# A change to a kernel

A Trainium2 kernel in raw Bass. Each change is traced through the code before it is run; then its result is given, and at the end why.

## The inputs

From the reference program:

~~~python
D_MODEL = 2048
BATCH = 1
SEQ = 256
DEPTH = 1
MOBA_HEADS = 8
MOBA_HEAD_DIM = 128
MOBA_WIDTH = MOBA_HEADS * MOBA_HEAD_DIM
MOBA_BLOCK = 256
MOBA_TOPK = 3
MOBA_Q_CHUNK = 64
PARTIAL_ROPE_DIM = MOBA_HEAD_DIM // 4
MLA_HEADS = 8
MLA_NOPE_DIM = 128
MLA_ROPE_DIM = 64
MLA_V_DIM = 128
MLA_Q_RANK = 512
MLA_KV_RANK = 256
MLA_WIDTH = MLA_HEADS * MLA_V_DIM
MLA_Q_BLOCK = 128
ROPE_THETA = 500000.0
D_FF = -(-8 * D_MODEL // (3 * 256)) * 256
EPS = 1e-6
N_BRANCHES = 2
IN_SIZES = (MOBA_WIDTH, MOBA_WIDTH, MOBA_WIDTH, MLA_Q_RANK, MLA_KV_RANK, MLA_ROPE_DIM, N_BRANCHES * D_MODEL)
IN_COLS = sum(IN_SIZES)
GLA_HEADS = 4
GLA_DK = 128
GLA_DV = 256
GLA_RANK = 16
GLA_TAU = 16.0
GLA_CHUNK = 64
DIFF_HEADS = 4
DIFF_DQK = 128
DIFF_DV = 2 * DIFF_DQK
Q_BLOCK = 128
D_FF_2 = 5632
CONV_W = 3
GLA_QK = GLA_HEADS * GLA_DK
GLA_V = GLA_HEADS * GLA_DV
DIFF_QK = DIFF_HEADS * 2 * DIFF_DQK
DIFF_V = DIFF_HEADS * DIFF_DV
MIX_WIDTH = GLA_V + DIFF_V
IN_COLS_2 = sum(IN_SPLITS)
def setup_inputs(seed=0):
    out = dict(first_inputs(seed))
    for name, value in second_inputs(seed + 1).items():
        if name != "x":
            out[name + "_2"] = value
    return out
def setup_inputs(seed=0):
    import zlib
    import numpy as np
    out = dict(_drawn_inputs(seed))
    spreads = {}
    factors = {'attn_norm': 5.311,
     'q_norm': 8.0,
     'kv_norm': 8.0,
     'b_alpha_2': 2.754,
     'lambda_q1_2': 8.0,
     'conv_b_2': 4.983,
     'ffn_norm': 8.0}
    for name, (base, spread) in spreads.items():
        noise = np.random.default_rng([zlib.crc32(name.encode()), seed]).standard_normal(out[name].shape)
        drawn = base * np.exp(spread * noise) if base else spread * noise
        out[name] = __import__('jax').numpy.asarray(drawn.astype(out[name].dtype))
    for name, factor in factors.items():
        out[name] = (out[name] * factor).astype(out[name].dtype)
    return out
~~~

## The kernel

This version passes the check below. Parts that the changes do not touch are left out, as marked.

~~~python
from contextlib import ExitStack
import numpy as np
import concourse.bass as bass
from concourse import mybir
F32 = mybir.dt.float32
F32R = mybir.dt.float32r
I32 = mybir.dt.int32
U16 = mybir.dt.uint16
ALU = mybir.AluOpType
ACT = mybir.ActivationFunctionType
AX = mybir.AxisListType
ds = bass.ds
P = 128
TT = 2
T = P * TT
W = 512
CK = 2
# ... lines 18 to 23 left out
KD = D // P
DT = D // W
DFF = 5632
KF = DFF // P
FT = DFF // W
# ... lines 29 to 43 left out
C2 = dict(gq=0, gk=512, gv=1024, gg=2048, ga=3072, dq=3088, dk=4112, dv=5136)
# ... lines 45 to 55 left out
LAMBDA_INIT = 0.2
A0, E0, H0, B0, R0, M0 = 0, 8192, 22528, 26624, 34816, 47104
END = 53200
# ... lines 59 to 65 stand in the diff
E_AGAIN = (7, 11)
E_FORMS = tuple(sorted(D_S2[:4] + E_AGAIN))
# ... lines 68 to 74 stand in the diff
    def __init__(self, no, run, stage, i, nk, forms, c0, g0, t0):
        self.no, self.run, self.stage, self.i, self.nk, self.forms = no, run, stage, i, nk, forms
        self.c0, self.g0, self.t0, self.par = c0, g0, t0, t0 % 2
        self.wide = stage in ("out", "ffn", "ffn2")
    def chunk(self, k, h):
        return self.c0 + 2 * k + h
    def set(self, k):
        return self.g0 + self.forms.index(k)
def places(runs):
    slots, prev, turn = [], [], []
    for order, (n, skips) in zip(PLACES, runs):
        at, start = 0, len(slots)
        for c in range(start, start + n):
            at += c in skips
            slot = order[at % 6]
            before = [b for b in range(start, c) if slots[b] == slot]
            prev.append(before[-1] if before else None)
# ... lines 92 to 137 left out
def two_blocks(nc, a, out):
    ctx = ExitStack()
    with ctx:
# ... lines 141 to 145 left out
        def at(name, word, shape, dt=F32):
            return nc.alloc_sbuf_tensor_at(name, [P] + shape, dt, offset=base + 4 * word)
        xa = [at("xa_hi", A0, [KD, T], F32R), at("xa_lo", A0 + 4096, [KD, T], F32R)]
        xb = [at("xb_hi", B0, [KD, T], F32R), at("xb_lo", B0 + 4096, [KD, T], F32R)]
# ... lines 150 to 155 left out
        xf = at("xf", f0, [3, 2, 4, P], F32R)
        xf_raw = at("xf_raw", f0, [3, 2, 4, P])
        xo = at("xo", M0 + 2048, [1, 2, 4, P], F32R)
        xo_raw = at("xo_raw", M0 + 2048, [1, 2, 4, P])
# ... lines 160 to 280 left out
        f_hi, f_lo, f_used = sem("f_hi"), sem("f_lo"), sem("f_used")
        t1_ok, t2_ok, t3_ok, t4_ok = sem("t1_ok"), sem("t2_ok"), sem("t3_ok"), sem("t4_ok")
        t_hi, t_lo, t_used = sem("t_hi"), sem("t_lo"), sem("t_used")
        xf_sum, xf_hi, xf_lo = sem("xf_sum"), sem("xf_hi"), sem("xf_lo")
# ... lines 285 to 369 left out
        order = [
            ("qkv", 6, KD, 0), ("gate0", 4, KD, 0), ("cq", 1, KD, 1), ("ckv", 1, KD, 1),
            ("uq", 3, 4, 0), ("ukv", 4, 2, 0),
            ("gate1", 4, KD, 0), ("branch", 8, 8, 4), ("out", 0, KD, 4), ("ffn", 0, KD, FT),
            ("down", 0, KF, 4), ("in2a", 2, KD, 0), ("ga", 1, CK, 0), ("in2b", NB, KD, 4),
            ("o2", 4, KD, 0), ("ffn2", 2 * F_FIRST, KD, FT), ("down2", 0, KF, 0)]
        n_chunk = n_tile = 0
        n_item = 0
        for name, tiles, k, items in order:
            PH[name] = (n_chunk, n_tile, n_item, k // CK)
            n_chunk += tiles * k // CK + (name == "ffn2")
            n_tile += tiles if name != "ga" else 0
            n_item += items
        SQ = dict(x=2, c=3, h=7, f=11, x2=13, m0=17, m1=18, x3=20, g0=23, g1=24)
# ... lines 384 to 390 left out
        for run, stages_of in enumerate((("out", "ffn", "down"), ("ffn2", "down2"))):
            tile0 = PH[stages_of[0]][1]
# ... lines 393 to 403 stand in the diff
        run_b, run_c = runs
        n_ffn = FT - F_FIRST
# ... lines 406 to 408 left out
        ffn_b = run_b[3:-2]
        d0, d1, e0, e1 = run_b[-2], run_b[-1], run_c[-2], run_c[-1]
        ends = [r[-1].chunk(r[-1].nk - 1, 1) + 1 for r in runs]
# ... lines 412 to 415 left out
        F_OLD2 = PH["ffn2"][0] + 2 * F_FIRST * KD // CK
        def last_in(slot, run=0):
            return max(c for c in range(ends[run]) if f_slot[c] == slot) + 1
        def old_use(p, c):
            start = (F_OLD, F_OLD2)[p.run]
            return max(n for n in range(start - RING, start) if n % RING // 2 == f_slot[c] % 2) + 1
        def evictions(run, par):
# ... lines 423 to 432 stand in the diff
            if p.wide:
                return tf[:, p.set(k) % 2], tf_raw[:, p.set(k) % 2]
# ... lines 435 to 442 left out
        def turns(item):
            i2, i3 = PH["ffn"][2], PH["down"][2]
            return item + 1 - (FT if item >= i3 else 0)
# ... lines 446 to 448 left out
        def needs(c, t):
            if c < RING:
                return HALVES.index((t, c // 2)) + 1
            return HALVES.index((1, c // 2)) + 1
# ... lines 453 to 455 left out
        def _(sp):
# ... lines 457 to 507 left out
            def turn_plane(m, h, t):
                sp.wait_ge(planes_ok, 2 * m + h + 1)
                if m:
                    sp.wait_ge(ff_out, m)
# ... lines 512 to 521 stand in the diff
                sp.wait_ge(planes2_ok[j], 2 * m + 2)
                sp.dma_start(tplanes2[j][:, h, :, t * P:(t + 1) * P], planes2[j][:, h, t, :], transpose=True)\
                    .then_inc(planes2_turned[j], 16)
            def beside_chunk2(p, k, h):
# ... lines 526 to 532 stand in the diff
                    for h in range(2):
                        c = p.chunk(k, h)
                        slot = f_slot[c]
# ... lines 536 to 539 left out
                        w, col = {"out": (w_out, (2 * p.i + h) * W), "ffn": ((w_gate, w_up)[h], p.i * W), "down": (w_down, (2 * p.i + h) * W),
                                  "ffn2": (w_f2, h * DFF + p.i * W), "down2": (w_fo2, (2 * p.i + h) * W)}[p.stage]
                        sp.dma_start(wf_raw[:, slot, 1, :, :], w[:, CK * k:CK * k + CK, col:col + W])\
                            .then_inc(f_in[slot], 16)
                        (beside_chunk2 if p.run else beside_chunk)(p, k, h)
# ... lines 545 to 563 left out
            couple("ffn2", w_f2, w_f2, 0, DFF, KD, F_FIRST)
# ... lines 565 to 574 left out
        def _(pe):
# ... lines 576 to 646 left out
            def plain(phase, k, x, n_pairs, sides=None, item=None):
                n0, t0, _, per = PH[phase]
# ... lines 649 to 656 left out
            def couple(phase, k, xs, n_pairs, hooks, sides=None, k0=(0, 0)):
                n0, t0, _, per = PH[phase]
# ... lines 659 to 757 left out
            n0, t0, _, per = PH["qkv"]
# ... lines 759 to 771 left out
            for c in range(per):
                for t in range(TT):
                    if c == 0 and t == 0:
                        continue
                    for h in {(1, 0): (2,), (1, 1): (3,), (2, 0): (4,), (2, 1): (5,),
                              (3, 0): (6,), (3, 1): (7,)}.get((c, t), ()):
# ... lines 778 to 787 left out
            tile(Count(n0), per, KD, xa, tiles_of(t0 + 1), (t0 + 1) % 2)
            with pe.Fori(1, 3) as i:
                for j in range(2):
                    tile(Count(n0, i, 2 * per), j * per, KD, xa, tiles_of(t0 + j, i, 2), (t0 + j) % 2)
            n0, t0, _, per = PH["gate0"]
            for j in range(4):
                tile(Count(n0), j * per, KD, xa, tiles_of(t0 + j), (t0 + j) % 2,
                     beside=lambda c, j=j: moba_steps(j * per + c))
            n0, t0, i0, per = PH["cq"]
            tile(Count(n0), 0, KD, xa, tiles_of(t0), t0 % 2, beside=lambda c: moba_steps(4 * per + c))
            n0, t0, _, per = PH["ckv"]
            tile(Count(n0), 0, KD, xa, tiles_of(t0), t0 % 2, width=W_CKV,
                 hook={4: lambda: turn(i0, stg, 0)})
            n0, t0, _, per = PH["uq"]
# ... lines 802 to 807 left out
            n0, t0, _, per = PH["ukv"]
# ... lines 809 to 823 left out
            n0, t0, _, per = PH["gate1"]
            for j in range(4):
# ... lines 826 to 831 left out
                tile(Count(n0), j * per, KD, xa, tiles_of(t0 + j), (t0 + j) % 2, beside=beside)
            i0 = PH["branch"][2]
            n0, t0, _, per = PH["branch"]
            for i in pairs(pe, DT):
                n = Count(n0, i, 2 * per)
                if isinstance(i, int):
                    pe.wait_ge(y_done, MH)
                    tile(n, 0, 8, xb, tiles_of(t0), t0 % 2, beside=lambda c: mla_steps(4 * KD // CK + c))
                    pe.wait_ge(y_done, 2 * MH)
                else:
                    tile(n, 0, 8, xb, tiles_of(t0, i, 2), t0 % 2)
                tile(n, per, 8, xb, tiles_of(t0 + 1, i, 2), (t0 + 1) % 2, k0=8,
                     hook=None if isinstance(i, int) else {0: lambda: turn(i + (i0 - 1), stg, 0)})
            i1, i2 = PH["out"][2], PH["ffn"][2]
# ... lines 846 to 851 left out
            def touch(p, name, begun):
# ... lines 853 to 855 left out
                first = p is runs[p.run][0]
                if name in ("c11", "c21") and not {"c11", "c21"} & (begun - {name}):
                    if first:
                        pe.wait_ge(acc_free[p.par], evictions(p.run, p.par))
                    else:
                        pe.wait_ge(tile_sum, 4 * p.no - 2)
                if name in ("c12", "c22") and not {"c12", "c22"} & (begun - {name}):
                    if first:
                        pe.wait_ge(acc_free[1 - p.par], evictions(p.run, 1 - p.par))
                    else:
                        pe.wait_ge(tile_sum, 4 * p.no)
                turned_out = FT if p.run and not p.wide else 0
# ... lines 868 to 879 left out
                return True
            def operand(p, kb, t):
                x = xa if p.stage == "out" else xb if p.wide else [ff_hi, ff_lo]
# ... lines 883 to 889 stand in the diff
                return [operand(p, 2 * k, 1)] + [[ef[:, D_S.index(k), j, f, :] for j in range(2)] for f in range(3)]
            def strassen(p, k, begun):
                ca, cb, g = p.chunk(k, 0), p.chunk(k, 1), p.set(k)
                end = k == p.forms[-1]
                late = "c11" not in begun
                sa, sb = f_slot[ca], f_slot[cb]
                b11, b21 = ([wf[:, sa, j, kk, :] for j in range(2)] for kk in range(2))
                t3, b22 = ([wf[:, sb, j, kk, :] for j in range(2)] for kk in range(2))
                tt = t_set(p, k)[0]
                t1, t2, t4 = ([tt[:, j, f, :] for j in range(2)] for f in range(3))
                (c11, c21), (c12, c22) = results_of(p)
                form = forms(p, k)
                a11, a12, a22 = operand(p, 2 * k, 0), operand(p, 2 * k + 1, 0), operand(p, 2 * k + 1, 1)
                pe.wait_ge(f_lo, ca + 1)
                product(bank_p1, a11, *b11, touch(p, "p1", begun), end)
                if not late:
# ... lines 906 to 912 stand in the diff
                    pe.wait_ge(ef_lo, len(D_S) * p.run + D_RUNS[p.run].index(k) + 1)
                product(bank_q7, form[FD], *t3, touch(p, "q7", begun), end)
                if not late:
                    product(c12, form[FG], *b22, False, False).then_inc(f_used, 1)
                pe.wait_ge(t_lo, g + 1)
                product(bank_q5, form[FE], *t1, touch(p, "q5", begun), end)
                product(bank_q6, form[FF_], *t2, touch(p, "q6", begun), end)
                if late:
                    product(c11, a12, *b21, touch(p, "c11", begun), False).then_inc(f_used, 1)
                    product(c12, form[FG], *b22, touch(p, "c12", begun), False).then_inc(f_used, 1)
                product(c21, a22, *t4, touch(p, "c21", begun), False).then_inc(t_used, 1)
            def plain_pair(p, k, begun, between=None):
                end = k == p.nk - 1
# ... lines 926 to 942 left out
            for p in run_b:
                begun = set()
                for k in range(p.nk):
# ... lines 946 to 950 left out
                    if p is out1 and k == p.nk - 1:
# ... lines 952 to 958 left out
                    if p is d0 and k % 2 == 0:
                        pe.wait_ge(side, i2 + k // 2 + 1)
                    if p is d1 and k == p.nk - 1:
# ... lines 962 to 964 left out
                    if k in p.forms:
                        strassen(p, k, begun)
# ... lines 967 to 969 left out
            n0, t0, _, per = PH["in2a"]
            pe.wait_ge(tile_sum, 4 * len(run_b) - 2)
            tile(Count(n0), 0, KD, xb, tiles_of(t0), t0 % 2, sides=i3,
                 hook={2: lambda: turn(i3 + 2, strip(2), 0), 3: lambda: turn(i3 + 3, strip(3), 1)})
            pe.wait_ge(tile_sum, 4 * len(run_b))
            tile(Count(n0), per, KD, xb, tiles_of(t0 + 1), (t0 + 1) % 2)
            n1 = PH["ga"][0]
            pe.wait_ge(lo_ready, n1 + 1)
            for kb in range(KD):
                o = misf[1][0:GR, 0:T]
                wh, wl = (x[:, n1 % RING, kb, 0:GR] for x in (hi_ga, lo_ga))
                nc.tensor.matmul(o, wh, xb[0][:, kb, :], start=kb == 0, stop=False)
                nc.tensor.matmul(o, wl, xb[0][:, kb, :], start=False, stop=False)
                last = nc.tensor.matmul(o, wh, xb[1][:, kb, :], start=False, stop=kb == KD - 1)
# ... lines 984 to 989 left out
            n0, t0, _, per = PH["in2b"]
# ... lines 991 to 1068 left out
            n0, t0, _, per = PH["o2"]
# ... lines 1070 to 1092 left out
            n0, t0, _, per = PH["ffn2"]
# ... lines 1094 to 1127 left out
        def _(act):
# ... lines 1129 to 1171 left out
            n0, t0, _, per = PH["qkv"]
# ... lines 1173 to 1240 left out
            def head_out(n, s, head0=MH):
                nc.scalar.activation(xb[0][:, head0 + 2 * n + s, :], misf[s][:, 0:T], ACT.Copy).then_inc(y_hi, 1)
# ... lines 1243 to 1248 left out
            n0, t0, _, per = PH["gate0"]
# ... lines 1250 to 1298 left out
            n0, t0, _, per = PH["gate1"]
# ... lines 1300 to 1330 left out
            def x_form_hi(stage, q):
                act.wait_ge(xf_sum, forms_due(stage, q))
# ... lines 1333 to 1342 left out
            def f_hi_of(p, k, h):
                c = p.chunk(k, h)
                act.wait_ge(f_in[f_slot[c]], 16 * f_turn[c])
                if f_prev[c] is None:
                    act.wait_ge(chunk_used, old_use(p, c))
                if k in p.forms and h == 1:
                    act.wait_ge(t3_ok, p.set(k) + 1)
                nc.scalar.activation(wf[:, f_slot[c], 0, :, :], wf_raw[:, f_slot[c], 1, :, :], ACT.Copy)\
                    .then_inc(f_hi, 1)
            def t_hi_of(p, k):
                tt, tr = t_set(p, k)
                act.wait_ge(t4_ok, p.set(k) + 1)
                nc.scalar.activation(tt[:, 0, :, :], tr[:, 1, :, :], ACT.Copy).then_inc(t_hi, 1)
# ... lines 1356 to 1372 left out
            def ff_split_hi(m, run=0):
                act.wait_ge(ff_out, FT * run + m + 1)
                act.wait_ge(ef_sum, len(D_S) * run + sum(k // 2 <= m for k in D_RUNS[run]))
                nc.scalar.activation(ff_hi[:, 4 * m:4 * m + 4, :], ff_raw[:, 4 * m:4 * m + 4, :], ACT.Copy)\
                    .then_inc(hi_side, 1)
                for q, k in enumerate(D_RUNS[run]):
                    if k // 2 == m:
                        dst, src = (ef4, ef4_raw) if run else (ef, ef_raw)
                        nc.scalar.activation(dst[:, q, 0, :, :], src[:, q, 1, :, :], ACT.Copy).then_inc(ef_hi, 1)
            def p1_copy(p):
                act.wait_ge(t_used, p.set(p.forms[-1]) + 1)
                if p.stage == "ffn2":
                    act.wait_ge(staged, stages(PH["ffn2"][2] + p.i - 1))
                elif p is e0:
                    act.wait_ge(ff_out, 2 * FT)
                elif p is e1:
                    act.wait_ge(tile_sum, 4 * (e0.no + 1))
                elif p in ffn_b:
                    act.wait_ge(staged, stages(i2 + p.i - 1))
                elif p in (out1, f0):
                    act.wait_ge(staged, stages(i1 + 2 * p.no - 2))
                elif p is d1:
                    act.wait_ge(staged, stages(i3 + 1))
                nc.scalar.activation(sums_of(p)[0][:, 0, :], misf[0][:, 0:W], ACT.Copy).then_inc(p1_out, 1)
            def first_chunks(p):
                f_hi_of(p, 0, 0)
                f_hi_of(p, 0, 1)
                if 0 in p.forms:
                    t_hi_of(p, 0)
# ... lines 1402 to 1408 left out
            def x2_hi(j, pair):
                side_hi(i3 + j, xb, 4 * j, [gfin[:, 4 * j + q:4 * j + q + 1] for q in range(4)], pair=pair)
# ... lines 1411 to 1418 left out
            side_hi(i1 - 1, xa, 4 * (DT - 1))
# ... lines 1420 to 1422 left out
            t_hi_of(out0, 3)
# ... lines 1424 to 1428 left out
            t_hi_of(out0, 5)
            for k, h in ((6, 1), (7, 0), (7, 1)):
                f_hi_of(out0, k, h)
            p1_copy(out0)
# ... lines 1433 to 1435 left out
            t_hi_of(out1, 3)
# ... lines 1437 to 1441 left out
            t_hi_of(out1, 5)
# ... lines 1443 to 1445 left out
            p1_copy(out1)
# ... lines 1447 to 1457 left out
            x_form_hi("ffn", 0)
            h_squares(2)
            f_hi_of(f0, 4, 1)
            x_form_hi("ffn", 1)
# ... lines 1462 to 1467 left out
            x_form_hi("ffn", 2)
# ... lines 1469 to 1472 left out
            f_hi_of(f1, 2, 0)
            for p in ffn_b:
# ... lines 1475 to 1493 stand in the diff
                    ff_split_hi(1)
                first_chunks(after)
# ... lines 1496 to 1498 left out
            for p in (d0, d1):
                for k in range(2, p.nk):
# ... lines 1501 to 1503 left out
                    if p is d0 and k == 2:
                        gates_on(ffn_b[-1])
                    if p is d0 and k in (3, 5):
                        plane_copy(FT - 1, k // 4)
                    if p is d0 and k == 11:
                        ff_copy(FT - 1)
                    if p is d0 and k % 2 == 0 and k // 2 + 1 < FT:
# ... lines 1511 to 1513 left out
                    if k in p.forms:
                        t_hi_of(p, k)
                p1_copy(p)
                if p is d0:
# ... lines 1518 to 1520 left out
            n0, t0, _, per = PH["in2a"]
# ... lines 1522 to 1587 left out
            for j in range(NB):
                for c in range(per):
# ... lines 1590 to 1612 left out
                    if g == 77:
                        side_hi(i4, xa, 0, gains(V_DIF, 2) * 2, 1)
                    if not early:
                        split(Count(n0), g)
            def last_heads(c):
                attention_steps(NB * KD // CK + c, DIFF_FIRST, 2 * MH, db, diff_out, True)
                split(Count(PH["o2"][0]), c)
                if c == 1:
                    side_hi(i4 + 1, xa, 4, gains(V_GLA, 2) * 2, 1)
# ... lines 1622 to 1625 left out
                if c == 4:
                    side_hi(i4 + 2, xa, 8, gains(V_DIF, 2) * 2, 0)
                if c == 6:
                    side_hi(i4 + 3, xa, 12, gains(V_GLA, 2) * 2, 1)
# ... lines 1630 to 1648 left out
            n0, t0, i6, per = PH["ffn2"]
            def x3_hi(h):
                half_hi(h, HALVES, xb, x3_turned, x3_hi_ok, V_PRE3)
# ... lines 1652 to 1666 left out
            for c in range(2 * per):
                for h in X3_AT.get(c, ()):
# ... lines 1669 to 1681 left out
                if c in (11, 13, 15):
                    x_form_hi("ffn2", (c - 11) // 2)
# ... lines 1684 to 1692 left out
            def plane_copy2(m, j, h):
                act.wait_ge(staged, stages(PH["ffn2"][2] + m) - 1 + j)
                nc.scalar.activation(planes2[j][:, h, :, :], halves_of((stg, stg2)[j][:, :, :])[h], ACT.Copy)\
                    .then_inc(planes2_ok[j], 1)
            def joined(m, j):
                act.wait_ge(planes2_turned[j], 64 * (m + 1))
                act.wait_ge(ff_out, FT + m)
# ... lines 1700 to 1702 left out
            def turned_copy(m, pair):
                act.wait_ge((a_turned, b_turned)[pair], 1)
                act.wait_ge(ff_out, FT + m)
# ... lines 1706 to 1722 left out
            f_hi_of(run_c[0], 1, 1)
            f_hi_of(run_c[0], 2, 0)
            for p in run_c[:n_ffn]:
# ... lines 1726 to 1751 stand in the diff
                    ff_split_hi(1, 1)
                f_hi_of(after, 0, 0)
                f_hi_of(after, 0, 1)
                if 0 in after.forms:
                    t_hi_of(after, 0)
# ... lines 1757 to 1760 left out
            for k in range(2, e0.nk):
# ... lines 1762 to 1764 left out
                if k == 4:
                    turned_copy(FT - 1, 0)
                    turned_copy(FT - 1, 1)
                if k == 2:
                    joined(FT - 2, 1)
                    scaled(run_c[n_ffn - 1])
                    tap(FT - 2)
                if k == 3:
                    gelu(FT - 2)
                if k in e0.forms:
                    t_hi_of(e0, k)
                if k == 6:
                    tap(FT - 1)
                if k == 12:
                    gelu(FT - 1)
                if k % 2 == 0 and k // 2 + 1 < FT:
                    ff_split_hi(k // 2 + 1, 1)
            p1_copy(e0)
# ... lines 1783 to 1789 left out
            first_chunks(e1)
            f_hi_of(e1, 1, 1)
            f_hi_of(e1, 2, 0)
            for k in range(2, e1.nk):
                if k != 2:
                    f_hi_of(e1, k, 0)
                f_hi_of(e1, k, 1)
# ... lines 1797 to 1802 left out
                if k in e1.forms:
                    t_hi_of(e1, k)
                if k == e1_sum:
                    p1_copy(e1)
            nc.scalar.activation(rs_tmp[:, 0:1], ident[:, 0:1], ACT.Sqrt)
            for t in range(TT):
                act.wait_ge(squares, SQ["g0"] + t - 1)
                for q, (h, c0, c1) in enumerate(last_parts[t]):
                    act.wait_ge(down2_sum, 2 * t + q + 1)
                    last = square(sums_of(e1)[h][:, t, c0:c1], tail_junk[:, h, c0:c1],
# ... lines 1813 to 1816 left out
        def _(dve):
# ... lines 1818 to 1892 left out
            n0, t0, _, per = PH["qkv"]
# ... lines 1894 to 1976 left out
            def moba_out(n, s):
                V.tensor_tensor(xb[1][:, 2 * n + s, :], misf[s][:, 0:T], xb[0][:, 2 * n + s, :].bitcast(F32),
                                ALU.subtract).then_inc(y_done, 1)
            n0, t0, _, per = PH["gate0"]
# ... lines 1981 to 2031 left out
            def head_out(n, s, head0=MH):
                y = head0 + 2 * n + s
                V.tensor_tensor(xb[1][:, y, :], misf[s][:, 0:T], xb[0][:, y, :].bitcast(F32), ALU.subtract)\
# ... lines 2035 to 2037 left out
            n0, t0, _, per = PH["gate1"]
# ... lines 2039 to 2061 left out
            for i in pairs(dve, DT):
                n = Count(n0, i, 2 * per)
                first = isinstance(i, int)
                for c in range(2 * per):
# ... lines 2066 to 2070 left out
                    if not first and c == 7:
                        side_lo(i + (i0 - 1), xa, i * 4 - 4)
# ... lines 2073 to 2075 left out
                                dve.wait_ge(acc_free[par], 2 * ((t0 + 1 - par) // 2))
                        results(n, per - 1)
                        gated(t0 % 2, stg, i * W)
# ... lines 2079 to 2085 stand in the diff
                chain.step(V.tensor_tensor(tmp, x[0][:, 2 * k:2 * k + 2, :].bitcast(F32),
                                           x[1][:, 2 * k:2 * k + 2, :].bitcast(F32), ALU.add))
                a11, a21 = (tmp[:, 0, t * P:(t + 1) * P] for t in range(2))
                a12, a22 = (tmp[:, 1, t * P:(t + 1) * P] for t in range(2))
                out = [x_place(stage, q)[1][:, 1, j, :] for j in range(4)]
# ... lines 2091 to 2094 left out
            def x_form_lo(stage, q):
                dve.wait_ge(xf_hi, forms_due(stage, q))
                x, raw_x = x_place(stage, q)
                V.tensor_tensor(x[:, 1, :, :], raw_x[:, 1, :, :], x[:, 0, :, :].bitcast(F32), ALU.subtract)\
                    .then_inc(xf_lo, 1)
            def sums(p, k):
                ca, cb, g = p.chunk(k, 0), p.chunk(k, 1), p.set(k)
                sa, sb, tr = f_slot[ca], f_slot[cb], t_set(p, k)[1]
                dve.wait_ge(f_in[sa], 16 * f_turn[ca])
                dve.wait_ge(f_in[sb], 16 * f_turn[cb])
                if not p.wide:
                    dve.wait_ge(t_used, g)
                elif g >= 2:
                    dve.wait_ge(t_used, g - 1)
                b11, b21 = (wf_raw[:, sa, 1, kk, :] for kk in range(2))
                b12, b22 = (wf_raw[:, sb, 1, kk, :] for kk in range(2))
                f1, f2, f4 = (tr[:, 1, f, :] for f in range(3))
                V.tensor_tensor(f1, b11, b12, ALU.add).then_inc(t1_ok, 1)
                V.tensor_tensor(b12, b12, b22, ALU.add).then_inc(t3_ok, 1)
                yield
                dve.wait_ge(t1_ok, g + 1)
                V.tensor_tensor(f2, f1, b22, ALU.add).then_inc(t2_ok, 1)
                dve.wait_ge(t2_ok, g + 1)
                V.tensor_tensor(f4, f2, b21, ALU.add).then_inc(t4_ok, 1)
                yield
            def f_lo_of(p, k, h):
                c = p.chunk(k, h)
                dve.wait_ge(f_hi, c + 1)
                V.tensor_tensor(wf[:, f_slot[c], 1, :, :], wf_raw[:, f_slot[c], 1, :, :],
                                wf[:, f_slot[c], 0, :, :].bitcast(F32), ALU.subtract).then_inc(f_lo, 1)
            def t_lo_of(p, k):
                tt, tr = t_set(p, k)
                dve.wait_ge(t_hi, p.set(k) + 1)
                V.tensor_tensor(tt[:, 1, :, :], tr[:, 1, :, :], tt[:, 0, :, :].bitcast(F32), ALU.subtract)\
                    .then_inc(t_lo, 1)
            def strassen(p, k):
                for _ in sums(p, k):
                    pass
                dve.wait_ge(t4_ok, p.set(k) + 1)
                f_lo_of(p, k, 0)
                f_lo_of(p, k, 1)
                t_lo_of(p, k)
# ... lines 2137 to 2143 left out
            def middle_end(p):
                du, us = sums_of(p)
                dve.wait_ge(x_ok, p.no + 1)
                V.tensor_tensor(us[:, 1, :], misf[1][:, 0:W], du[:, 1, :], ALU.add).then_inc(y_ok, 1)
            def finish(p):
                du = sums_of(p)[0]
                out = stg if p is e0 else du
                dve.wait_ge(f_used, p.chunk(p.nk - 1, 0) + 1)
                if not p.forms:
# ... lines 2153 to 2158 left out
            def finish_up(p):
                us = sums_of(p)[1]
                out = stg2 if p is e0 else us
                dve.wait_ge(f_used, p.chunk(p.nk - 1, 1) + 1)
                if not p.forms:
# ... lines 2164 to 2182 left out
            def ff_forms(m, run=0):
                for q, k in enumerate(D_RUNS[run]):
                    if k // 2 == m:
                        dve.wait_ge(ff_out, FT * run + m + 1)
# ... lines 2187 to 2190 left out
                        if run:
# ... lines 2192 to 2196 left out
            def ff_split_lo(m, run=0):
                dve.wait_ge(hi_side, (i2, PH["ffn2"][2])[run] + m + 1)
                V.tensor_tensor(ff_lo[:, 4 * m:4 * m + 4, :], ff_raw[:, 4 * m:4 * m + 4, :],
                                ff_hi[:, 4 * m:4 * m + 4, :].bitcast(F32), ALU.subtract).then_inc(side, 1)
                for q, k in enumerate(D_RUNS[run]):
                    if k // 2 == m:
                        dve.wait_ge(ef_hi, len(D_S) * run + q + 1)
                        dst, src = (ef4, ef4_raw) if run else (ef, ef_raw)
                        V.tensor_tensor(dst[:, q, 1, :, :], src[:, q, 1, :, :], dst[:, q, 0, :, :].bitcast(F32),
                                        ALU.subtract).then_inc(ef_lo, 1)
            def x2_lo(j, pair):
                side_lo(i3 + j, xb, 4 * j, [gfin[:, 4 * j + q:4 * j + q + 1] for q in range(4)], pair=pair)
            i3 = PH["down"][2]
            def h_lo(j):
# ... lines 2211 to 2228 stand in the diff
            results(Count(F_OLD), -1)
            mix(Count(odd + 2 * (DT - 1)), D + (DT - 1) * W, lambda: f_lo_of(out0, 0, 1))
            x_form_lo("out", 0)
# ... lines 2232 to 2236 left out
            side_lo(i1 - 1, xa, 4 * (DT - 1))
            strassen(out0, 3)
# ... lines 2239 to 2242 left out
            strassen(out0, 5)
# ... lines 2244 to 2254 left out
            strassen(out1, 3)
# ... lines 2256 to 2258 left out
            strassen(out1, 5)
# ... lines 2260 to 2263 left out
            middle_end(out1)
# ... lines 2265 to 2280 left out
            x_forms("ffn", 0)
            f_lo_of(f0, 3, 1)
            f_lo_of(f0, 4, 0)
            x_form_lo("ffn", 0)
            f_lo_of(f0, 4, 1)
            dve.wait_ge(side, i1 + 2)
            x_forms("ffn", 1)
            f_lo_of(f0, 5, 0)
            x_form_lo("ffn", 1)
# ... lines 2290 to 2293 left out
            x_forms("ffn", 2)
            f_lo_of(f0, 6, 1)
            x_form_lo("ffn", 2)
            f_lo_of(f0, 7, 0)
            f_lo_of(f0, 7, 1)
            for done in (p1_out, v_ok, x_ok, y_ok):
                V.engine_nop().then_inc(done, 1)
# ... lines 2301 to 2322 stand in the diff
                    f_lo_of(after, 0, 1)
                    finish(p)
                    f_lo_of(after, 1, 0)
                    finish_up(p)
                    ff_forms(2)
            for p in (d0, d1):
                for k in range(1, p.nk):
                    if k == 1:
                        f_lo_of(p, 1, 1)
                        if p is d0:
                            gated_up(ffn_b[-1])
                        else:
                            new_strip(d0, 1)
                    elif k in p.forms:
                        strassen(p, k)
# ... lines 2338 to 2340 left out
                    if p is d0 and k % 2 == 0 and k // 2 + 1 < FT:
# ... lines 2342 to 2344 left out
                middle_end(p)
                if p is d0:
# ... lines 2347 to 2352 left out
            n0, t0, _, per = PH["in2a"]
# ... lines 2354 to 2479 left out
            for j in range(NB):
                for c in range(per):
# ... lines 2482 to 2512 left out
                    if g == 77:
                        side_lo(i4, xa, 0, gains(V_DIF, 2) * 2, 1)
                    if due(g, GLA_FIRST, GLA_PERIOD, 4, GH) is None:
                        split(Count(n0), g)
            def last_heads(c):
                diff_steps(NB * KD // CK + c)
                split(Count(PH["o2"][0]), c)
                if c == 1:
                    side_lo(i4 + 1, xa, 4, gains(V_GLA, 2) * 2, 1)
# ... lines 2522 to 2527 left out
                if c == 4:
                    side_lo(i4 + 2, xa, 8, gains(V_DIF, 2) * 2, 0)
                if c == 6:
                    side_lo(i4 + 3, xa, 12, gains(V_GLA, 2) * 2, 1)
# ... lines 2532 to 2558 left out
            n0, t0, i6, per = PH["ffn2"]
# ... lines 2560 to 2564 left out
            def x3_lo(h):
                half_lo(h, HALVES, xb, x3_hi_ok, x3_side, V_PRE3)
# ... lines 2567 to 2586 left out
            for c in range(2 * per):
                for h in X3_AT.get(c, ()):
# ... lines 2589 to 2591 left out
                if c in (10, 12, 14):
                    x_forms("ffn2", (c - 10) // 2)
                if c in (12, 14):
                    x_form_lo("ffn2", (c - 12) // 2)
# ... lines 2596 to 2625 left out
            V.engine_nop().then_inc(chunk_used, 1)
            f_lo_of(run_c[0], 0, 1)
            f_lo_of(run_c[0], 1, 0)
# ... lines 2629 to 2665 stand in the diff
                    f_lo_of(after, 0, 1)
                    finish(p)
                    f_lo_of(after, 1, 0)
                    finish_up(p)
                    ff_forms(2, 1)
            for k in range(1, e0.nk):
                if k == 1:
                    f_lo_of(e0, 1, 1)
                elif k in e0.forms:
                    strassen(e0, k)
# ... lines 2676 to 2678 left out
                if k == 2:
                    taps(FT - 2, 1)
                    taps(FT - 2, 2)
                if k == 3:
                    gated_conv(FT - 2)
                if k in (7, 11):
                    taps(FT - 1, 1 if k == 7 else 2)
                if k == 14:
                    gated_conv(FT - 1)
                if k % 2 == 0 and k // 2 + 1 < FT:
# ... lines 2689 to 2691 left out
            middle_end(e0)
            f_lo_of(e1, 0, 0)
            f_lo_of(e1, 0, 1)
            finish(e0)
            f_lo_of(e1, 1, 0)
# ... lines 2697 to 2704 left out
            def forms_again(k, used):
                dve.wait_ge(t_used, used)
                tmp = sums_of(e1)[1][:, 0, :].rearrange("p (a b) -> p a b", a=2)
# ... lines 2708 to 2720 left out
            for k in range(1, e1.nk):
                if k == 1:
                    f_lo_of(e1, 1, 1)
                elif k in e1.forms:
                    strassen(e1, k)
                else:
                    f_lo_of(e1, k, 0)
                    f_lo_of(e1, k, 1)
                if k + 4 == E_AGAIN[0]:
                    forms_again(E_AGAIN[0], e0.set(D_S2[AGAIN_PLACE]) + 1)
                if k + 3 == E_AGAIN[0]:
                    forms_again_lo(1)
                if k + 2 == E_AGAIN[1]:
                    forms_again(E_AGAIN[1], e1.set(E_AGAIN[0]) + 1)
# ... lines 2735 to 2738 left out
                if k == e1_sum:
                    middle(e1)
                    middle_end(e1)
            d_sum, u_sum = sums_of(e1)
            def part_sum(t, h):
                dst, par = (d_sum, u_sum)[h], (e1.par, 1 - e1.par)[h]
                dve.wait_ge(y_ok, e1.no + 1)
# ... lines 2746 to 2784 left out
        def _(pool):
# ... lines 2786 to 2868 left out
            pool.wait_ge(t_used, e1.set(D_S2[1]) + 1)
# ... lines 2870 to 2887 left out
~~~

## The check

Each version is built for the chip and then run in the instruction-level simulator with its race detector on. The run must end, and the outputs must be finite and agree with the reference within bounds. A version can fail by a data race, a semaphore race, a deadlock, NaN or inf, wrong values, a read of memory that it has not written, or a refusal by the build. The simulator fills memory that was never written with NaN and refuses most reads of bytes that still belong to an earlier tile.

## Change 1, to the kernel above

~~~diff
--- before.py
+++ after.py
@@ -59,7 +59,8 @@
 V_ATT, V_Q, V_KV, V_FFN, V_FIN, V_PRE2, V_PRE3, V_BAL, V_GLA, V_DIF, V_ROWS = 0, 16, 20, 22, 38, 54, 70, 86, 90, 92, 94
 V_CW, V_CB = 94, 94 + 3 * KF
 V_ALL = V_CB + KF
-F_S = (0, 3, 5)
+S_K = dict(out=(0, 3, 5), ffn=(0, 2, 4), ffn2=(0, 2, 4))
+S_AT = dict(out=(3, 1, 2), ffn=(0, 1, 2), ffn2=(0, 1, 2))
 D_S = (4, 7, 10, 13, 16, 19)
 D_S2 = (5, 9, 13, 16, 19)
 D_RUNS = (D_S, D_S2)
@@ -68,7 +69,6 @@
 PLACES = ((1, 0, 3, 5, 2, 4), (0, 1, 2, 4, 3, 5))
 F_FIRST = 1
 O_S = (3, 5)
-X_ORDERS = ((0, 1, 2), (0, 1, 2), (0, 1, 2))
 E_S = ()
 FD, FE, FF_, FG = 0, 1, 2, 3
 class Pair:
@@ -393,11 +393,11 @@
             for stage in stages_of:
                 first = F_FIRST if stage == "ffn2" else 0
                 for i in range(first, dict(out=DT // 2, ffn=FT, ffn2=FT, down=DT // 2, down2=DT // 2)[stage]):
-                    nk, forms = KD // CK, F_S
+                    nk, forms = KD // CK, S_K.get(stage)
                     if stage in ("down", "down2"):
                         nk, forms = KF // CK, E_FORMS if stage == "down2" and i else D_RUNS[run]
                     elif i == first:
-                        forms = dict(out=O_S, ffn=E_S, ffn2=F_S[1:])[stage]
+                        forms = dict(out=O_S, ffn=E_S, ffn2=S_K["ffn2"][1:])[stage]
                     p = Pair(sum(map(len, runs)), run, stage, i, nk, forms, c, g, tile0)
                     runs[run].append(p)
                     c, g = c + 2 * p.nk, g + len(p.forms)
@@ -423,10 +423,11 @@
             n = PH["ffn2"][1] + 2 * F_FIRST if run else PH["out"][1]
             return 2 * len(range(par, n, 2))
         def forms_due(stage, q):
-            at = ("out", "ffn", "ffn2").index(stage)
-            return len(F_S) * at + X_ORDERS[at].index(q) + 1
+            before = ("out", "ffn", "ffn2").index(stage)
+            return sum(len(S_K[s]) for s in ("out", "ffn", "ffn2")[:before]) + q + 1
         def x_place(stage, q):
-            return (xo[:, 0], xo_raw[:, 0]) if stage == "out" and q == 0 else (xf[:, q], xf_raw[:, q])
+            j = S_AT[stage][q]
+            return (xo[:, 0], xo_raw[:, 0]) if j == 3 else (xf[:, j], xf_raw[:, j])
         def sums_of(p):
             return (dsum, usum) if p.wide else (dsum_d, usum_d)
         def t_set(p, k):
@@ -512,10 +513,13 @@
                 sp.dma_start(tplanes[:, h, :, t * P:(t + 1) * P], planes[:, h, t, :], transpose=True)\
                     .then_inc(planes_turned, 16)
             def beside_chunk(p, k, h):
-                if p in ffn_b and k == 7:
-                    turn_plane(p.i - 1, 0, h)
-                if (p in ffn_b[1:] or p is d0) and k == 0:
-                    turn_plane(FT - 2 if p is d0 else p.i - 2, 1, h)
+                if p in ffn_b and (k, h) == (7, 0):
+                    turn_plane(p.i - 1, 0, 0)
+                if p in ffn_b and (k, h) == (7, 1):
+                    turn_plane(p.i - 1, 0, 1)
+                    turn_plane(p.i - 1, 1, 0)
+                if (p in ffn_b[1:] or p is d0) and (k, h) == (0, 1):
+                    turn_plane(FT - 2 if p is d0 else p.i - 2, 1, 1)
                 if p is d0 and k in (8, 9):
                     turn_plane(FT - 1, k - 8, h)
             def turn_plane2(m, j, h, t):
@@ -526,7 +530,7 @@
                 if p.stage == "ffn2" and k >= 6:
                     turn_plane2(p.i - 1, 0, k - 6, h)
                 m = FT - 2 if p is e0 else p.i - 2
-                if p.run and p is not e1 and m >= 0 and k < 2:
+                if p.run and p is not e1 and m >= 0 and (k, h) in ((0, 0), (0, 1), (1, 0), (1, 1)):
                     turn_plane2(m, 1, k, h)
             def pair_chunks(p):
                 for k in range(p.nk):
@@ -883,7 +887,7 @@
                 return [x[j][:, kb, t * P:(t + 1) * P] for j in range(2)]
             def forms(p, k):
                 if p.wide:
-                    return [[x_place(p.stage, F_S.index(k))[0][:, j, f, :] for j in range(2)] for f in range(4)]
+                    return [[x_place(p.stage, S_K[p.stage].index(k))[0][:, j, f, :] for j in range(2)] for f in range(4)]
                 if p.run:
                     place = AGAIN_PLACE if p is e1 and k in E_AGAIN else D_S2.index(k)
                     return [[ef4[:, place, j, f, :] for j in range(2)] for f in range(4)]
@@ -906,7 +910,7 @@
                     product(c11, a12, *b21, False, False).then_inc(f_used, 1)
                 pe.wait_ge(f_lo, cb + 1)
                 if p.wide and p.i <= p.run + 1:
-                    pe.wait_ge(xf_lo, forms_due(p.stage, F_S.index(k)))
+                    pe.wait_ge(xf_lo, forms_due(p.stage, S_K[p.stage].index(k)))
                 if p is e1 and k in E_AGAIN:
                     pe.wait_ge(again_lo, E_AGAIN.index(k) + 1)
                 if p in (d0, e0):
@@ -1475,19 +1479,20 @@
                 gates_on(run_b[p.no - 1])
                 f_hi_of(p, 2, 1)
                 f_hi_of(p, 3, 0)
+                t_hi_of(p, 2)
                 f_hi_of(p, 3, 1)
                 f_hi_of(p, 4, 0)
-                t_hi_of(p, 3)
                 plane_copy(p.i - 1, 0)
                 f_hi_of(p, 4, 1)
                 f_hi_of(p, 5, 0)
+                t_hi_of(p, 4)
                 plane_copy(p.i - 1, 1)
                 f_hi_of(p, 5, 1)
                 f_hi_of(p, 6, 0)
-                t_hi_of(p, 5)
-                for k, h in ((6, 1), (7, 0), (7, 1)):
-                    f_hi_of(p, k, h)
+                f_hi_of(p, 6, 1)
                 p1_copy(p)
+                f_hi_of(p, 7, 0)
+                f_hi_of(p, 7, 1)
                 after = run_b[p.no + 1]
                 if after is d0:
                     ff_split_hi(0)
@@ -1726,26 +1731,28 @@
                 f_hi_of(p, 2, 1)
                 if p.i > F_FIRST:
                     tap(p.i - 2)
+                f_hi_of(p, 3, 0)
+                t_hi_of(p, 2)
+                if p.i > F_FIRST:
                     joined(p.i - 2, 1)
                     scaled(run_c[p.i - F_FIRST - 1])
-                f_hi_of(p, 3, 0)
                 f_hi_of(p, 3, 1)
                 f_hi_of(p, 4, 0)
-                t_hi_of(p, 3)
+                f_hi_of(p, 4, 1)
                 plane_copy2(p.i - 1, 0, 0)
-                f_hi_of(p, 4, 1)
+                f_hi_of(p, 5, 0)
+                t_hi_of(p, 4)
                 plane_copy2(p.i - 1, 0, 1)
                 if p.i > F_FIRST:
                     gelu(p.i - 2)
-                f_hi_of(p, 5, 0)
+                f_hi_of(p, 5, 1)
                 plane_copy2(p.i - 1, 1, 0)
-                f_hi_of(p, 5, 1)
+                f_hi_of(p, 6, 0)
+                f_hi_of(p, 6, 1)
+                p1_copy(p)
                 plane_copy2(p.i - 1, 1, 1)
-                f_hi_of(p, 6, 0)
-                t_hi_of(p, 5)
-                for k, h in ((6, 1), (7, 0), (7, 1)):
-                    f_hi_of(p, k, h)
-                p1_copy(p)
+                f_hi_of(p, 7, 0)
+                f_hi_of(p, 7, 1)
                 after = run_c[p.i - F_FIRST + 1]
                 if after is e0:
                     ff_split_hi(0, 1)
@@ -2079,7 +2086,7 @@
                     split(n, c)
             i1, i2 = PH["out"][2], PH["ffn"][2]
             def x_forms(stage, q):
-                k, x, n = F_S[q], xa if stage == "out" else xb, forms_due(stage, q)
+                k, x, n = S_K[stage][q], xa if stage == "out" else xb, forms_due(stage, q)
                 if n > 1:
                     dve.wait_ge(xf_sum, n - 1)
                 tmp = usum[:, 0, :].rearrange("p (a b) -> p a b", a=2)
@@ -2211,18 +2218,24 @@
                 side_lo(i1 + j, xb, 4 * j, gains(V_FFN + 4 * j), pair=j % 2)
             def to_next(p):
                 after = run_b[p.no + 1]
-                more = sums(after, 0)
-                next(more)
-                if p.forms:
-                    middle_end(p)
-                next(more)
-                dve.wait_ge(t4_ok, after.set(0) + 1)
-                f_lo_of(after, 0, 0)
+                if p not in ffn_b:
+                    more = sums(after, 0)
+                    next(more)
+                    if p.forms:
+                        middle_end(p)
+                    next(more)
+                    dve.wait_ge(t4_ok, after.set(0) + 1)
+                    f_lo_of(after, 0, 0)
+                else:
+                    for _ in sums(after, 0):
+                        pass
+                    dve.wait_ge(t4_ok, after.set(0) + 1)
+                    f_lo_of(after, 0, 0)
                 f_lo_of(after, 0, 1)
                 t_lo_of(after, 0)
-                f_lo_of(after, 1, 0)
                 finish(p)
                 finish_up(p)
+                f_lo_of(after, 1, 0)
             x_forms("out", 0)
             f_lo_of(out0, 0, 0)
             x_forms("out", 1)
@@ -2301,22 +2314,22 @@
             to_next(f0)
             for p in ffn_b:
                 f_lo_of(p, 1, 1)
-                f_lo_of(p, 2, 0)
+                strassen(p, 2)
                 gated_up(run_b[p.no - 1])
-                f_lo_of(p, 2, 1)
-                strassen(p, 3)
-                f_lo_of(p, 4, 0)
-                f_lo_of(p, 4, 1)
-                strassen(p, 5)
-                for k in (6, 7):
+                f_lo_of(p, 3, 0)
+                f_lo_of(p, 3, 1)
+                strassen(p, 4)
+                for k in (5, 6):
                     f_lo_of(p, k, 0)
                     f_lo_of(p, k, 1)
                 middle(p)
+                middle_end(p)
+                f_lo_of(p, 7, 0)
+                f_lo_of(p, 7, 1)
                 after = run_b[p.no + 1]
                 if after.stage == "ffn":
                     to_next(p)
                 else:
-                    middle_end(p)
                     ff_split_lo(0)
                     ff_split_lo(1)
                     f_lo_of(after, 0, 0)
@@ -2629,37 +2642,36 @@
             x_form_lo("ffn2", 2)
             for p in run_c[:n_ffn]:
                 f_lo_of(p, 1, 1)
-                f_lo_of(p, 2, 0)
+                strassen(p, 2)
                 if p.i > F_FIRST:
                     taps(p.i - 2, 1)
-                f_lo_of(p, 2, 1)
+                f_lo_of(p, 3, 0)
                 if p.i > F_FIRST:
                     taps(p.i - 2, 2)
-                strassen(p, 3)
-                f_lo_of(p, 4, 0)
-                f_lo_of(p, 4, 1)
+                f_lo_of(p, 3, 1)
+                strassen(p, 4)
+                f_lo_of(p, 5, 0)
+                f_lo_of(p, 5, 1)
                 if p.i > F_FIRST:
                     gated_conv(p.i - 2)
-                strassen(p, 5)
-                for k in (6, 7):
-                    f_lo_of(p, k, 0)
-                    f_lo_of(p, k, 1)
+                f_lo_of(p, 6, 0)
+                f_lo_of(p, 6, 1)
                 middle(p)
+                middle_end(p)
+                f_lo_of(p, 7, 0)
+                f_lo_of(p, 7, 1)
                 after = run_c[p.i - F_FIRST + 1]
                 if after.wide:
-                    more = sums(after, 0)
-                    next(more)
-                    middle_end(p)
-                    next(more)
+                    for _ in sums(after, 0):
+                        pass
                     dve.wait_ge(t4_ok, after.set(0) + 1)
                     f_lo_of(after, 0, 0)
                     f_lo_of(after, 0, 1)
                     t_lo_of(after, 0)
-                    f_lo_of(after, 1, 0)
                     finish(p)
                     finish_up(p)
+                    f_lo_of(after, 1, 0)
                 else:
-                    middle_end(p)
                     ff_split_lo(0, 1)
                     ff_split_lo(1, 1)
                     f_lo_of(after, 0, 0)
~~~

### Trace

1. The hunks, in order.
 - Constants: `F_S` becomes `S_K` (out 0,3,5; ffn and ffn2 0,2,4), `S_AT` maps forms to xf/xo, and `X_ORDERS` goes.
 - Pair list: `forms` comes from `S_K`; the first ffn2 pair gets (2,4).
 - `forms_due` and `x_place` are rewritten.
 - SP: `turn_plane` calls move between chunks (planes_ok, ff_out, planes_turned). The run-2 condition is spelled out.
 - PE: two index lookups change.
 - ACT, both ffn loops: t_hi moves to k=2 and k=4, p1_copy goes ahead of the k=7 chunks, and plane copies shift.
 - DVE: x_forms index, `to_next`, and both ffn loops. `strassen` is at 2 and 4, `middle_end` follows `middle`, and f_lo(after,1,0) comes last.

2. Form counts. The old `forms_due` gave out 1,2,3, ffn 4,5,6 and ffn2 7,8,9. The new sum of lengths plus q+1 gives 0+q+1, 3+q+1, 6+q+1, which are the same values. `S_AT["out"]=(3,1,2)` sends q=0 to `xo[:, 0]` and q=1,2 to xf 1 and 2, as before. The index never exceeds 2 in xf, whose first size is 3, because j == 3 is diverted. The places are identical, so buffer reuse between stages is unchanged.

3. Are the operand blocks of the new forms ready? x_forms reads `2 * k:2 * k + 2`. For ffn q=1, k=2 means blocks 4,5 (before, 6,7). `dve.wait_ge(side, i1 + 2)` stands ahead of it and covers item j=1, blocks 4..7. For q=2, k=4 means blocks 8,9 (before, 10,11), both in item j=2. For ffn2 the halves are indexed `c // 2`: chunks 2 and 3 share half 1, and 4 and 5 share half 2. The set required is the same.

4. Do PE and the forms agree on k? `S_K[p.stage].index(k)` is called only under `k in p.forms`. out0 has (3,5), giving indices 1,2 of (0,3,5). run_c[0] has (2,4), giving 1,2 of (0,2,4). f0 has (). All lookups are found. For f1 the waits are xf_lo 4,5,6; the three `x_form_lo("ffn", q)` are issued before the loop. For ffn2, `x_form_lo("ffn2", 2)` is also ahead of the loop. This closes.

5. Sums sets in an ffn pair with first set g. The tables alternate by `p.set(k) % 2`. sums(p,2), set g+1, waits t_used g, so set g-1 is consumed. sums(p,4), set g+2, waits t_used g+1, so k=0's set is consumed. sums(after,0), set g+3, waits g+2, so k=2's is consumed. DVE has issued f_lo and t_lo for each of those first, so PE can reach them.

6. f_hi order on ACT in an ffn_b pair: (2,0) before the loop or by the previous trip's tail, then (2,1), (3,0), t_hi 2, (3,1), (4,0), (4,1), (5,0), t_hi 4, (5,1), (6,0), (6,1), p1_copy, (7,0), (7,1). Chunks ascend, so `dve.wait_ge(f_hi, c + 1)` counts the right one. DVE order is (1,1), 2, (3,0), (3,1), 4, (5,*), (6,*), middle, middle_end, (7,*): also ascending, so f_lo counts hold.

7. Is there a cycle at k=2? DVE strassen waits f_in of (2,0),(2,1), then f_hi, then t_hi. ACT's (2,1) waits `t3_ok` set+1, which DVE raises in sums before needing any f_hi. Then (3,0) waits only for its load. Six slots, possibly distance five after a skip, put its predecessor at local chunk 0 or 1. PE frees those after f_lo 0, t_lo 0, and `tile_sum` 4*p.no-2 and 4*p.no, raised by finish and finish_up of the previous pair, already issued. No cycle. At k=4 the loads of local 8,9 have predecessors around 2..4, whose f_lo are issued too.

8. p1_copy earlier. It waits t_used of set(4)+1; PE gets that from k=4 alone, whose f_lo and t_lo DVE issues before middle. `end = k == p.forms[-1]` is now k=4, so the special banks are closed then, and the plain k=5..7 add to c banks. It overwrites dsum row 0 after `staged` reaches the previous item's stages. That item's gated_up is issued on DVE after strassen(p,2), before middle. The wait for k=7 chunks now sits behind p1_copy, but PE k=4 needs none of them.

9. middle_end straight after middle: does it read something unfinished? It has `dve.wait_ge(x_ok, p.no + 1)`, with du written in middle, so same-engine order does not carry it. Each pair still calls it once: `to_next` skips it for ffn_b, the else branch lost its copy, and f0 has no forms and receives the nops. out0 keeps the old path. The y_ok count therefore stays one per pair.

10. Was delaying f_lo(after,1,0) behind finish harmful? finish waits `f_used` for p's (7,0) and finish_up for (7,1); both f_lo were issued above. PE needs after's (1,0) only later. No loop.

11. SP turns in run b. At (7,0): turn_plane(m,0,0), m=p.i-1, waits planes_ok 2m+1. At (7,1): (m,0,1) and (m,1,0), waiting 2m+2. ACT gives the second after (5,0) and t_hi 4, whose loads precede (7,1) on SP. The fourth, (m,1,1), goes at the next pair's (0,1). Total per m is still four, 64. The last, m=FT-2, is issued in d0 at (0,1). The pair f1 has m=0 and no earlier remainder, as `ffn_b[1:]` says. The turns remain one SP stream; the Trainium skill's DMA page, on transposes, warns of two descriptor streams, and none is added.

12. SP turns in run c. The tuple test equals k<2. At (6,0) it waits planes2_ok[0] 2m+2, made after f_hi(5,0) and t_hi 4: loads already issued. At the next pair's (0,0) it waits planes2_ok[1] 2m+2, whose second increment now follows p1_copy. That needs PE at k=4 of the previous pair, all loaded. No cycle.

13. Convolution order in run c. ACT tap comes before t_hi 2, and joined and scaled after it; DVE taps come after strassen(p,2). gelu needs taps 2, issued before strassen(p,4) on DVE, while ACT reaches gelu after t_hi 4. gated_conv needs gelu and comes after f_lo(5,1), whose f_hi is issued after gelu on ACT. The order is consistent. Planes for j=0 are recopied after t3_ok of set 4, past the taps. For j=1 the copy no longer has a t3_ok behind gated_conv; `joined` waits ff_out FT+m for its own destination, and its body is left out. The source tplanes2[1] is read by joined on ACT, ahead of plane_copy2(m,1,1).

14. The riskiest new access is the earlier p1_copy into dsum beside the delayed gated_up. It closes by `act.wait_ge(staged, stages(i2 + p.i - 1))`. The residual risk is in hidden bodies (joined, middle, touch). The forecast is that the version passes.

Verdict before the run: it passes the check (chance of passing: 83 in 100).

### Result

The version passed the check.

## Why change 1 passed

A near version failed with a data race:

~~~text
RaceCondition: Single-core race (core 0)
READ(wf_raw_75) without proper synchronization with prior op WRITE(wf_74) which is DVE instruction #600, but this READ is only synchronized with DVE instructions through #595.
Prior Instruction I-18846 : DVE TensorTensor wait:S[f_hi]>=65 out=[dt.float32r@wf_74_set+5120:[[12288, 128], [1, 1024]]] in=[dt.float32@wf_raw_75_set+5120:[[12288, 128], [1, 1024]], dt.float32@wf_74_set+4096:[[12288, 128], [1, 1024]]] op=AluOpType.subtract  update:S[f_lo]++1
[cut]
~~~

From that version to this one:

~~~diff
--- before.py
+++ after.py
@@ -2228,8 +2228,8 @@
                     f_lo_of(after, 0, 0)
                 else:
-                    f_lo_of(after, 0, 0)
                     for _ in sums(after, 0):
                         pass
                     dve.wait_ge(t4_ok, after.set(0) + 1)
+                    f_lo_of(after, 0, 0)
                 f_lo_of(after, 0, 1)
                 t_lo_of(after, 0)
@@ -2663,8 +2663,8 @@
                 after = run_c[p.i - F_FIRST + 1]
                 if after.wide:
-                    f_lo_of(after, 0, 0)
                     for _ in sums(after, 0):
                         pass
                     dve.wait_ge(t4_ok, after.set(0) + 1)
+                    f_lo_of(after, 0, 0)
                     f_lo_of(after, 0, 1)
                     t_lo_of(after, 0)
~~~

`f_lo_of` works in place. It subtracts the high part from `wf_raw[:, f_slot[c], 1, :, :]` and writes `wf[:, f_slot[c], 1, :, :]`, the same bytes under another name. `sums(after, 0)` reads b11 and b21 from that plane, so every raw read must come before the low split. The change rebuilds this tail in both ffn loops. It stays right because the generator is drained first, then `dve.wait_ge(t4_ok, after.set(0) + 1)`, then `f_lo_of(after, 0, 0)`. The t4 sum is the last reader (b21), and it follows the b11 read through the t1 and t2 waits.

The near version put `f_lo_of(after, 0, 0)` ahead of `sums`. Its message names the write: DVE #600, waiting f_hi>=65, so chunk 64, at offset 5120, which is slot 2, plane 1. By the pair count, chunk 64 is the first chunk of the third ffn pair, so this is the `to_next` branch. The unordered READ of wf_raw is likely the b11 read of the first sum. The rule comes from the message and from the aliasing in the code. The Vector engine page adds that the DRAIN after every DVE op does not make a same-engine read after a write safe. Ordering alone would not repair the near version, since the sums would take the low part for the raw weights (not run).

On a chip. No chip run of this version is shown, and a pass in the simulator leaves that open.

The trace in hindsight. The forecast was right. No single step decided it: steps 5, 7, 8 and 9 close the set reuse, the possible cycles, the early `p1_copy` and the `x_ok` order, but none tests the in-place overwrite of the raw plane in the rebuilt tail, which the near version broke. Step 11 is false in part: "(m,0,1) and (m,1,0), waiting 2m+2". The code waits `2 * m + h + 1`, so (m,0,1) waits 2m+1, and just (m,1,0) waits 2m+2. Step 13 rests on the left-out bodies of `joined`, `tap`, `gelu` and `taps`. The pass settles for the simulator the doubts about those bodies and about `middle` and `touch`.

To carry over. When a change reorders the sums and the in-place low split of a weight chunk, check that every reader of the raw plane is issued before the split and is covered by a wait, here `t4_ok`.
